# A change to a kernel

A Trainium2 kernel in raw Bass for eight cores. Each change is traced through the code before it is run; then its result is given, and at the end why.

## The inputs

From the reference program:

~~~python
D_MODEL = 1024
BATCH = 8
SEQ = 2048
DEPTH = 1
CHUNK = 64
N_META = 16
Q_BLOCK = 128
D_MIX = D_MODEL
D_POOL = D_MIX // 2
POOL_WINDOWS = (2, 4, 8, 16)
N_POOL_GROUPS = len(POOL_WINDOWS)
POOL_GROUP = D_POOL // N_POOL_GROUPS
N_HEADS = 4
QK_NOPE = 128
QK_ROPE = 64
V_HEAD = 128
D_ATTN = N_HEADS * V_HEAD
Q_LORA = 256
KV_LORA = 128
ROPE_THETA = 10000.0
EPS = 1e-6
SPLIT_POINTS = (D_POOL, 2 * D_POOL, 2 * D_POOL + Q_LORA,
                2 * D_POOL + Q_LORA + KV_LORA,
                2 * D_POOL + Q_LORA + KV_LORA + QK_ROPE)
D_IN = 2 * D_POOL + Q_LORA + KV_LORA + QK_ROPE + D_ATTN
def setup_inputs(seed: int = 0) -> dict:
    key = jax.random.key(seed)
    ks = jax.random.split(key, 16)
    f32 = jnp.float32
    def nrm(k, shape, scale):
        return jax.random.normal(k, shape, f32) * scale
    return {
        "x": nrm(ks[0], (BATCH, SEQ, D_MODEL), 1.0),
        "meta_tokens": nrm(ks[1], (N_META, D_MODEL), 1.0),
        "norm_g": 1.0 + nrm(ks[2], (DEPTH, D_MODEL), 0.02),
        "w_in": nrm(ks[3], (DEPTH, D_MODEL, D_IN), D_MODEL ** -0.5),
        "q_norm_g": 1.0 + nrm(ks[4], (DEPTH, Q_LORA), 0.02),
        "w_q_b": nrm(ks[5], (DEPTH, Q_LORA, N_HEADS * (QK_NOPE + QK_ROPE)), Q_LORA ** -0.5),
        "kv_norm_g": 1.0 + nrm(ks[6], (DEPTH, KV_LORA), 0.02),
        "w_kv_b": nrm(ks[7], (DEPTH, KV_LORA, N_HEADS * (QK_NOPE + V_HEAD)), KV_LORA ** -0.5),
        "pool_w": nrm(ks[8], (DEPTH, N_POOL_GROUPS, POOL_GROUP, POOL_GROUP), POOL_GROUP ** -0.5),
        "pool_scale": 1.0 + nrm(ks[9], (DEPTH, D_POOL), 0.02),
        "w_out": nrm(ks[10], (DEPTH, D_MIX, D_MODEL), D_MIX ** -0.5),
        "final_norm_g": 1.0 + nrm(ks[11], (D_MODEL,), 0.02),
    }
~~~

## The kernel

This version passes the check below. Parts that the changes do not touch are left out, as marked.

~~~python
import numpy as np
from contextlib import ExitStack
import concourse.bass as bass
import concourse.mybir as mybir
from concourse.bass_utils import run_bass_kernel_spmd
F32 = mybir.dt.float32
BF16 = mybir.dt.bfloat16
AF = mybir.ActivationFunctionType
ALU = mybir.AluOpType
D = 1024
NMETA = 16
EPS = 1e-6
SCALE = float((128 + 64) ** -0.5)
WIN = (2, 4, 8, 16)
NP = 8
NT = 16
# ... lines 17 to 34 stand in the diff
        out += [("op", p, i, 0), ("op", p, i, 1), ("ssq", 2 * p + i), ("fin", 2 * p + i)]
# ... lines 36 to 43 stand in the diff
def schedule():
    def latent(p):
        return [e for e in latent_units(p) if e[0] not in ("sq", "xs") or e[1] <= NT]
    ev = [("sq", 0), ("xs", 0), ("xtr", 0), ("sq", 1), ("xs", 1), ("lat", 0), ("sq", 2), ("cn", 0), ("xs", 2),
          ("wa", 0), ("wa", 1), ("ctr", 0)]
# ... lines 49 to 51 left out
    for p in range(NP):
        gates = [("ga", p, 0), ("ga", p, 1), ("pg", p, 0), ("pg", p, 1)]
        rows = []
# ... lines 55 to 60 left out
        steps = attention_steps(p)
        n_units = sum(e[0] in ON_PE for e in fill)
        done, at = 0, 0
        ev += gates[:1] + [("sc", steps[0])] + late[:2] + gates[1:]
        for i, st in enumerate(steps):
# ... lines 66 to 68 left out
            while at < len(fill) and (done < want - 1e-9 or fill[at][0] not in ON_PE):
                done += fill[at][0] in ON_PE
                ev.append(fill[at])
# ... lines 72 to 78 stand in the diff
    ev += late
    ev += [("ot", NP - 1)] + project_units(NP - 1)
    return ev
# ... lines 82 to 88 stand in the diff
    x_d = din("x", (S, D))
    meta_d = din("meta", (NMETA, D))
    wlat_d = din("w_lat", (128, 8, 448))
    wag_d = din("w_ag", (128, 8, 512))
    wpi_d = din("w_pi", (128, 8, 512))
    wpg_d = din("w_pg", (128, 8, 512))
    wqT_d = din("w_qT", (128, 4, 256))
    wkT_d = din("w_kT", (128, 4, 128))
    wqr_d = din("w_qr", (128, 2, 2, 2, 128))
    wv_d = din("w_v", (128, 4, 128))
    poolw_d = din("pool_w", (128, 4, 128))
    wo_d = din("w_o", (128, 8, D))
    gin_d = din("g_in", (128, D))
    gqkv_d = din("g_qkv", (128, 384))
    psc_d = din("p_scale", (128, 4))
# ... lines 104 to 115 stand in the diff
    for e in plan:
        if e[0] == "sc":
            step_no[e[1]] = len(step_no)
    squares, n_sq = {}, 0
    for e in plan:
# ... lines 121 to 138 stand in the diff
        def sb(name, shape, dt, at=None):
            size = (int(np.prod(shape[1:])) * mybir.dt.size(dt) + 63) // 64 * 64
            off = lo[0] if at is None else at
            if at is None:
                lo[0] += size
                assert lo[0] <= nc.sbuf_top, (name, lo[0], nc.sbuf_top)
            return nc.alloc_sbuf_tensor_at(name, list(shape), dt, offset=off)
        wlat = sb("wlat", (128, 8, 448), BF16)
        wag = sb("wag", (128, 8, 512), BF16)
        wpi = sb("wpi", (128, 8, 512), BF16)
        wpg = sb("wpg", (128, 8, 512), BF16)
        wo = sb("wo", (128, 8, D), BF16)
        wabs = sb("wabs", (128, 2, 4, 128), BF16)
        wqr = sb("wqr", (128, 2, 2, 2, 128), BF16)
        wv = sb("wv", (128, 4, 128), BF16)
        wp = sb("wp", (128, 4, 128), BF16)
        ident = sb("ident", (128, 128), BF16)
# ... lines 156 to 159 left out
        rotm = sb("rotm", (128, 128), F32)
# ... lines 161 to 169 stand in the diff
        xs = [sb("xs%d" % i, (128, D), BF16) for i in range(3)]
        sq = sb("sq", (128, D), BF16)
# ... lines 172 to 184 stand in the diff
        sgp = sb("sgp", (128, 4, 256), F32)
        ta = sb("ta", (128, 4, 272), F32)
# ... lines 187 to 194 stand in the diff
        aoT = [sb("aoT%d" % i, (128, 4, 256), BF16) for i in range(2)]
# ... lines 196 to 198 left out
        wqT = sb("wqT", (128, 4, 256), BF16, at=y_at)
        wkT = sb("wkT", (128, 4, 128), BF16, at=y_at + 2048)
# ... lines 201 to 208 left out
        filled = [sem("filled%d" % b) for b in range(NB)]
        emptied = [sem("emptied%d" % b) for b in range(NB)]
# ... lines 211 to 217 stand in the diff
        def xn_of(t):
            if t == 0:
# ... lines 220 to 238 stand in the diff
                if what in seen:
                    return False
                seen.add(what)
                return True
            def after(key):
                b, n = ring[key]
                e.wait_ge(emptied[b], n)
# ... lines 246 to 252 stand in the diff
                        e.wait_ge(emptied[b], n - 1)
                if kind == "xtr":
                    t = ev[1]
                    M = rows_of(t)[0]
                    e.wait_ge(s_xs, t + 1)
                    for c in range(8):
                        ins = e.transpose(out=unit_bf(b)[:, c, 0:M], in_=xs[t % 3][0:M, 128 * c:128 * c + 128],
                                          identity=ident[0:M, 0:M])
                    ins.then_inc(filled[b], 1)
                elif kind == "lat":
                    t = ev[1]
# ... lines 264 to 276 stand in the diff
                    e.wait_ge(s_cn, t + 1)
                    for k in range(4):
                        ins = e.transpose(out=unit_bf(b)[:, k, 0:M], in_=cn[t % 2][0:M, 128 * k:128 * k + 128],
# ... lines 280 to 313 left out
                elif kind == "v":
                    p, k = ev[1:]
                    if first("wv"):
                        e.wait_ge(d_wv, 16)
                    if k == 0:
# ... lines 319 to 342 stand in the diff
                                           rhs=xm[:, c, :], start=(c == 0), stop=(c == 7))
                    ins.then_inc(filled[b], 1)
                elif kind in ("pi", "pg"):
# ... lines 346 to 352 stand in the diff
                                           lhsT=w[:, c, 128 * (2 * k + g):128 * (2 * k + g) + 128],
                                           rhs=xnT[p % 3][:, c, :], start=(c == 0), stop=(c == 7))
                    ins.then_inc(filled[b], 1)
# ... lines 356 to 364 left out
                elif kind == "ot":
                    p = ev[1]
                    e.wait_ge(s_ao, 8 * (p + 1))
                    for h in range(4):
                        for i in range(2):
                            ins = e.transpose(out=unit_bf(b)[:, 2 * h + i, :],
                                              in_=ao[p % 2][:, i, 128 * h:128 * h + 128], identity=ident[:])
                    ins.then_inc(filled[b], 1)
# ... lines 373 to 379 stand in the diff
                    for c in range(8):
                        if c == 4 and first(("attn", p)):
                            after(("ot", p))
                        src = (poT[p % 2][:, c] if c < 4 else aoT[p % 2][:, c - 4])[:, 128 * i:128 * i + 128]
                        ins = e.matmul(bank[:, 0:512], lhsT=src, rhs=wo[:, c, 512 * hf:512 * hf + 512],
# ... lines 385 to 461 stand in the diff
                    t = ev[1]
                    M = rows_of(t)[0]
# ... lines 464 to 468 left out
                elif kind == "xtr":
                    t = ev[1]
                    M = rows_of(t)[0]
                    e.wait_ge(filled[b], n)
                    e.activation(out=xn_of(t), in_=unit_bf(b)[:, :, 0:M], func=AF.Copy).then_inc(emptied[b], 1)
                elif kind == "lat":
# ... lines 475 to 512 stand in the diff
                    e.wait_ge(filled[b], n)
                    if p >= 2:
                        e.wait_ge(s_ao, 8 * (p - 1))
                    e.activation(out=sga[p % 2][:, i, :], in_=bank[:, 0:512], func=AF.Silu).then_inc(emptied[b], 1)
# ... lines 517 to 528 left out
                elif kind == "pg":
                    p, k = ev[1:]
                    e.wait_ge(filled[b], n)
                    if p:
                        b2, n2 = ring["pm", p - 1, k]
                        e.wait_ge(emptied[b2], n2)
# ... lines 535 to 577 stand in the diff
            e.tensor_scalar(out=gqkv[:, 256:384], in0=gqkv[:, 256:384], scalar1=float(128 ** 0.5), scalar2=None,
                            op0=ALU.mult).then_inc(s_gqs, 1)
            e.wait_ge(d_gin, 16)
# ... lines 581 to 587 stand in the diff
                    t = ev[1]
                    M = rows_of(t)[0]
                    if t == 0:
                        e.wait_ge(s_gin, 1)
                    if t >= 3:
                        b2, n2 = ring["xtr", t - 3]
                        e.wait_ge(filled[b2], n2)
                    e.wait_ge(s_rstd, t + 1)
                    e.scalar_tensor_tensor(out=xs[t % 3][0:M, :], in0=xt[t % 3][0:M, :],
                                           scalar=stat[0:M, 2 * t + 1:2 * t + 2], in1=gin[0:M, :],
                                           op0=ALU.mult, op1=ALU.mult).then_inc(s_xs, 1)
                elif kind == "cn":
# ... lines 600 to 606 stand in the diff
                        table = rotm[0:M, :]
# ... lines 608 to 611 left out
                    if t:
                        e.wait_ge(s_cn, t)
                    if t >= 2:
# ... lines 615 to 629 stand in the diff
                        ins = e.tensor_tensor(out=twice[:, :, h, :],
                                              in0=kab[0:M, 0, h, :].unsqueeze(1).broadcast_to([M, 2, 32]),
                                              in1=kab[0:M, 1, 1 - h, :].unsqueeze(1).broadcast_to([M, 2, 32]), op=ALU.add)
                    ins.then_inc(s_cn, 1)
# ... lines 634 to 643 left out
                elif kind == "qr":
# ... lines 645 to 650 left out
                    e.wait_ge(emptied[b], n)
                    e.tensor_tensor(out=qr[p % 3][:, hp, :], in0=tcs[:, 0, :], in1=tcs[:, 1, :],
                                    op=ALU.add).then_inc(s_qr, 1)
                elif kind == "v" and ev[2] == 2:
# ... lines 655 to 696 stand in the diff
                    e.wait_ge(emptied[b2], n2)
                    if p == 0 and k == 0:
                        e.wait_ge(d_psc, 16)
                    e.wait_ge(filled[b], n)
                    for g in range(2):
                        ins = e.scalar_tensor_tensor(out=poT[p % 2][:, 2 * k + g, :], in0=bank[:, 256 * g:256 * g + 256],
                                                     scalar=psc[:, 2 * k + g:2 * k + g + 1], in1=sgp[:, 2 * k + g, :],
                                                     op0=ALU.mult, op1=ALU.mult)
# ... lines 705 to 711 stand in the diff
                            e.wait_ge(emptied[b2], n2)
                        if p >= 2:
                            b2, n2 = ring["ot", p - 2]
                            e.wait_ge(filled[b2], n2)
                    for h in range(2):
                        hd = head_no(p, hp, h)
# ... lines 718 to 759 left out
        def pool(e):
            def weights(out, src, done, k):
                n = 8 // k
                for q in range(k):
                    e.dma_start(out=out[:, n * q:n * q + n, :], in_=src[:, n * q:n * q + n, :]).then_inc(done, 16)
            def root(src, dst, M, add, s_mean, k):
                e.tensor_scalar(out=stat[0:M, dst:dst + 1], in0=stat[0:M, src:src + 1], scalar1=add, scalar2=None,
                                op0=ALU.add).then_inc(s_mean, 1)
                e.wait_ge(s_mean, k + 1)
                return e.tensor_tensor(out=stat[0:M, dst:dst + 1], in0=stat[0:M, dst:dst + 1], in1=cst[0:M, 2:3],
                                       op=ALU.pow)
# ... lines 771 to 788 stand in the diff
                if kind == "sq":
# ... lines 790 to 795 stand in the diff
                    M = rows_of(t)[0]
                    e.wait_ge(s_sq, squares[ev])
                    e.tensor_tensor(out=stat[0:M, c0 + 2:c0 + 4], in0=stat[0:M, c0:c0 + 2], in1=cst[0:M, 0:2],
                                    op=ALU.add).then_inc(s_lms, 1)
# ... lines 800 to 805 stand in the diff
                        e.wait_ge(d_gfin, 16)
                        e.tensor_scalar(out=gfin[:], in0=gfin[:], scalar1=32.0, scalar2=None,
                                        op0=ALU.mult).then_inc(s_gfin, 1)
                    e.wait_ge(s_oss, j + 1)
                    root(SB3 + 2 * j, SB3 + 2 * j + 1, 128, D * EPS, s_oms, j).then_inc(s_ors, 1)
        def sync(e):
            def x_load(t):
                M = rows_of(t)[0]
# ... lines 814 to 868 left out
def make_inputs(inputs, S=2048):
    f = lambda a: np.ascontiguousarray(np.asarray(a, dtype=np.float32))
    L = S + NMETA
# ... lines 872 to 886 left out
    shared = {
# ... lines 888 to 899 left out
        "g_qkv": f(np.broadcast_to(np.concatenate([np.asarray(inputs["q_norm_g"][0]),
                                                   np.asarray(inputs["kv_norm_g"][0])]).reshape(1, 384), (128, 384))),
        "p_scale": f(np.asarray(inputs["pool_scale"][0]).reshape(4, 128).T),
# ... lines 903 to 909 stand in the diff
    for b in range(x.shape[0]):
# ... lines 911 to 915 left out
def kernel(**inputs):
    S = 2048
# ... lines 918 to 923 left out
~~~

## The check

Each version is built for the chip and then run in the instruction-level simulator with its race detector on. The run must end, and the outputs must be finite and agree with the reference within bounds. A version can fail by a data race, a semaphore race, a deadlock, NaN or inf, wrong values, a read of memory that it has not written, or a refusal by the build. The simulator fills memory that was never written with NaN and refuses most reads of bytes that still belong to an earlier tile.

## Change 1, to the kernel above

~~~diff
--- before.py
+++ after.py
@@ -17,18 +17,16 @@
 NB = 3
 def rows_of(t):
     return (NMETA, 0) if t == 0 else (128, NMETA + 128 * (t - 1))
-def kb_range(m):
-    return (0, 80) if m == 0 else (80 + 128 * (m - 1), 80 + 128 * m)
 def attention_steps(p):
-    return [(p, hp, m) for hp in range(2) for m in list(range(2 * p + 1)) + ["e"]]
+    return [(p, hp, d) for hp in range(2) for d in range(p + 1)]
 def latent_units(p):
     a, b = 2 * p + 1, 2 * p + 2
     return [("sq", a + 2), ("xtr", a), ("sq", b + 2), ("xtr", b), ("xs", a + 2), ("lat", a), ("cn", a), ("xs", b + 2),
             ("lat", b), ("ctr", a), ("cn", b), ("v", p, 0), ("ctr", b), ("qr", p, 0), ("v", p, 1), ("qa", p, 0),
             ("qr", p, 1), ("v", p, 2), ("qa", p, 1)]
 def pool_units(p):
-    return [("pi", p, 0), ("pi", p, 1), ("win", p, 0), ("win", p, 1), ("win", p, 2), ("win", p, 3), ("pm", p, 0),
-            ("win", p, 4), ("pm", p, 1)]
+    return [("pi", p, 0), ("pi", p, 1), ("win", p, 0), ("win", p, 1), ("win", p, 2), ("win", p, 3), ("mean", p, 0),
+            ("pm", p, 0), ("mean", p, 1), ("pm", p, 1)]
 def project_units(p):
     out = []
     for i in range(2):
@@ -36,8 +34,6 @@
     return out
 ON_PE = ("xtr", "lat", "ctr", "wa", "qa", "qr", "v", "ga", "pim", "pi", "pg", "pm", "ot", "op")
 AHEAD = 2
-def in_ring(e):
-    return e[0] in ON_PE and e[0] != "lat"
 def merged(*rows):
     keyed = [((i + 0.5) / len(r), n, i, e) for n, r in enumerate(rows) for i, e in enumerate(r)]
     return [k[3] for k in sorted(keyed)]
@@ -72,7 +68,7 @@
                 at += 1
             if i:
                 ev.append(("pv", steps[i - 1]))
-                if steps[i - 1][2] == "e":
+                if steps[i - 1][2] == p:
                     ev.append(("ao",) + steps[i - 1][:2])
         ev += fill[at:]
         late = [("pv", steps[-1]), ("ao", p, 1)]
@@ -82,7 +78,8 @@
 def build_nc(S):
     assert S == 128 * NT
     L = S + NMETA
-    LK = L + 64
+    PAD = 48
+    LK = PAD + L + 64
     nc = bass.Bass("TRN2", target_bir_lowering=False)
     def din(name, shape):
         return nc.dram_tensor(name, list(shape), F32, kind="ExternalInput").ap()
@@ -104,12 +101,12 @@
     gfin_d = din("g_fin", (128, D))
     rot_d = din("rot_t", (128, NP, 768))
     rotm_d = din("rotm_t", (NMETA, 128))
-    id_d = din("ident", (128, 128))
+    id_d = din("ident", (128, 130))
     out_d = nc.dram_tensor("out", [S, D], F32, kind="ExternalOutput").ap()
     plan = schedule()
     ring = {}
     for e in plan:
-        if in_ring(e):
+        if e[0] in ON_PE:
             assert e not in ring, e
             ring[e] = (len(ring) % NB, len(ring) // NB + 1)
     step_no = {}
@@ -121,18 +118,15 @@
         if e[0] in ("sq", "lat"):
             n_sq += 1 if e[0] == "sq" else 2
             squares[e] = n_sq
-    full_no, edge_no = {}, {}
-    for st in step_no:
-        (edge_no if st[2] == "e" else full_no)[st] = len(edge_no if st[2] == "e" else full_no)
-    full_at = {f: step_no[st] for st, f in full_no.items()}
-    edge_at = {f: step_no[st] for st, f in edge_no.items()}
+    edge_no = {st: i for i, st in enumerate(st for st in step_no if st[2] == st[0])}
+    edge_at = {i: step_no[st] for st, i in edge_no.items()}
     xr_order = [e[1] for e in plan if e[0] == "fin"]
     assert xr_order == list(range(NT))
     with ExitStack() as es:
         def sem(name):
             return es.enter_context(nc.semaphore(name))
         banks = [es.enter_context(nc.psum_tensor("bank%d" % i, [128, 512], F32)) for i in range(8)]
-        sbank, obank, lbank, gbank = banks[0:2], banks[2:4], banks[4], banks[5:8]
+        sbank, obank, gbank = banks[0:3], banks[3:5], banks[5:8]
         def unit_bf(b):
             return gbank[b][:].bitcast(BF16).rearrange("p (c m) -> p c m", c=8)
         lo = [(nc.sbuf_base + 63) // 64 * 64]
@@ -161,9 +155,7 @@
         cst = sb("cst", (128, 4), F32)
         stat = sb("stat", (128, 2 * (NT + 1) + 4 * (NT + 1) + 2 * NT), F32)
         SB2, SB3 = 2 * (NT + 1), 6 * (NT + 1)
-        ckvT = sb("ckvT", (128, LK), BF16)
-        krA = sb("krA", (128, LK), BF16)
-        krB = sb("krB", (128, LK), BF16)
+        keys = sb("keys", (128, 2, LK), BF16)
         Vaug = sb("Vaug", (128, NT, 4, 130), BF16)
         Vedge = sb("Vedge", (128, AHEAD + 1, 4, 130), BF16)
         xt = [sb("xt%d" % i, (128, D), F32) for i in range(3)]
@@ -172,13 +164,14 @@
         xm = sb("xm", (128, 8, NMETA), BF16)
         xnT = [sb("xnT%d" % i, (128, 8, 256), BF16) for i in range(3)]
         cn = [sb("cn%d" % i, (128, 512), BF16) for i in range(2)]
+        lraw = [sb("lraw%d" % i, (128, 448), F32) for i in range(2)]
         kab = sb("kab", (128, 2, 2, 32), F32)
         cqT = [sb("cqT%d" % i, (128, 2, 256), BF16) for i in range(2)]
         qa = [sb("qa%d" % i, (128, 2, 2, 256), BF16) for i in range(AHEAD + 1)]
         rot = [sb("rot%d" % i, (128, 768), F32) for i in range(2)]
         tcs_at = lo[0]
         tcs = sb("tcs", (128, 2, 256), F32)
-        ident_f = sb("ident_f", (128, 128), F32, at=tcs_at)
+        ident_f = sb("ident_f", (128, 130), F32, at=tcs_at)
         qr = [sb("qr%d" % i, (128, 2, 256), BF16) for i in range(AHEAD + 1)]
         sga = [sb("sga%d" % i, (128, 2, 512), F32) for i in range(2)]
         pin = sb("pin", (128, 4, 272), F32)
@@ -187,8 +180,7 @@
         tb = sb("tb", (128, 3, 272), F32)
         pld = sb("pld", (128, 4, 256), BF16)
         poT = [sb("poT%d" % i, (128, 4, 256), BF16) for i in range(2)]
-        pTb = [sb("pTb%d" % i, (128, 512), BF16) for i in range(3)]
-        pTe = [sb("pTe%d" % i, (128, 2, 128), BF16) for i in range(2)]
+        pTb = [sb("pTb%d" % i, (128, 512), BF16) for i in range(4)]
         pTd = [sb("pTd%d" % i, (128, 2, 2, 128), BF16) for i in range(2)]
         rden = sb("rden", (128, 8), F32)
         ao = [sb("ao%d" % i, (128, 2, 512), BF16) for i in range(2)]
@@ -211,7 +203,7 @@
         s_cst, s_kz, s_ones, s_pz = sem("s_cst"), sem("s_kz"), sem("s_ones"), sem("s_pz")
         s_ident, s_gqs, s_gin, s_gfin, s_kab = sem("s_ident"), sem("s_gqs"), sem("s_gin"), sem("s_gfin"), sem("s_kab")
         s_sq, s_ms, s_rstd, s_xs = sem("s_sq"), sem("s_ms"), sem("s_rstd"), sem("s_xs")
-        s_lat, s_lms, s_lrs, s_lfree, s_cn = sem("s_lat"), sem("s_lms"), sem("s_lrs"), sem("s_lfree"), sem("s_cn")
+        s_lms, s_lrs, s_cn = sem("s_lms"), sem("s_lrs"), sem("s_cn")
         s_qr, s_win, s_pld, s_halo = sem("s_qr"), sem("s_win"), sem("s_pld"), sem("s_halo")
         s_sc, s_ex, s_pv, s_rd, s_ao = sem("s_sc"), sem("s_ex"), sem("s_pv"), sem("s_rd"), sem("s_ao")
         s_oss, s_oms, s_ors, s_fin = sem("s_oss"), sem("s_oms"), sem("s_ors"), sem("s_fin")
@@ -220,19 +212,23 @@
                 return xm[:, :, :]
             i = (t - 1) % 2
             return xnT[(t - 1) // 2 % 3][:, :, 128 * i:128 * i + 128]
-        def key_place(buf, t):
+        def key_place(t):
             if t == 0:
-                return buf[:, 0:NMETA]
-            lo_ = NMETA + 256 * ((t - 1) // 2) + 64 * ((t - 1) % 2)
-            return buf[:, lo_:lo_ + 256].rearrange("q (s k) -> q s k", s=2)[:, :, 0:64]
-        def edge_keys(buf, p):
-            return buf[:, 144 + 256 * p:272 + 256 * p]
+                return keys[:, :, PAD:64]
+            lo_ = 64 + 256 * ((t - 1) // 2) + 64 * ((t - 1) % 2)
+            return keys[:, :, lo_:lo_ + 256].rearrange("q b (s k) -> q b s k", s=2)[:, :, :, 0:64]
+        def key_block(m):
+            return slice(128 * m, 128 * m + 128)
+        def edge(p):
+            return slice(192 + 256 * p, 320 + 256 * p)
         def head_no(p, hp, h):
             return 4 * p + 2 * hp + h
         def o_ap(p, hp, h, i, lo_, hi_):
             return obank[h][:, 130 * i + lo_:130 * i + hi_]
-        def p_full(st):
-            return pTb[full_no[st] % 3]
+        def s_bank(st, h):
+            return sbank[(2 * step_no[st] + h) % 3]
+        def p_of(st, h):
+            return pTb[(2 * step_no[st] + h) % 4]
         def pe(e):
             seen = set()
             def first(what):
@@ -246,7 +242,7 @@
             e.wait_ge(s_ident, 1)
             for ev in plan:
                 kind = ev[0]
-                if in_ring(ev):
+                if kind in ON_PE:
                     b, n = ring[ev]
                     bank = gbank[b]
                     if n > 1:
@@ -264,13 +260,11 @@
                     M = rows_of(t)[0]
                     after(("xtr", t))
                     if first("wlat"):
-                        e.wait_ge(d_wlat, 64)
-                    if t:
-                        e.wait_ge(s_lfree, t)
+                        e.wait_ge(d_wlat, 32)
                     for c in range(8):
-                        ins = e.matmul(lbank[0:M, 0:448], lhsT=xn_of(t)[:, c, :], rhs=wlat[:, c, :],
+                        ins = e.matmul(bank[0:M, 0:448], lhsT=xn_of(t)[:, c, :], rhs=wlat[:, c, :],
                                        start=(c == 0), stop=(c == 7))
-                    ins.then_inc(s_lat, 1)
+                    ins.then_inc(filled[b], 1)
                 elif kind == "ctr":
                     t = ev[1]
                     M = rows_of(t)[0]
@@ -319,24 +313,20 @@
                         after(("ctr", 2 * p + 1))
                     elif k == 1:
                         after(("ctr", 2 * p + 2))
-                    if k < 2:
-                        k0, k1 = kb_range(2 * p + k)
-                        keys, M = ckvT[:, k0:k1], k1 - k0
-                    else:
-                        keys, M = edge_keys(ckvT, p), 128
-                    e.matmul(bank[0:M, 0:512], lhsT=keys, rhs=wv[:].rearrange("q h d -> q (h d)"),
+                    which = key_block(2 * p + k) if k < 2 else edge(p)
+                    e.matmul(bank[:, 0:512], lhsT=keys[:, 0, which], rhs=wv[:].rearrange("q h d -> q (h d)"),
                              start=True, stop=True).then_inc(filled[b], 1)
                 elif kind == "ga":
                     p, i = ev[1:]
                     if first("wag"):
-                        e.wait_ge(d_wag, 64)
+                        e.wait_ge(d_wag, 32)
                     for c in range(8):
                         ins = e.matmul(bank[:, 0:512], lhsT=xn_of(2 * p + 1 + i)[:, c, :], rhs=wag[:, c, :],
                                        start=(c == 0), stop=(c == 7))
                     ins.then_inc(filled[b], 1)
                 elif kind == "pim":
                     if first("wpi"):
-                        e.wait_ge(d_wpi, 64)
+                        e.wait_ge(d_wpi, 32)
                     for g in range(4):
                         for c in range(8):
                             ins = e.matmul(bank[:, 16 * g:16 * g + 16], lhsT=wpi[:, c, 128 * g:128 * g + 128],
@@ -346,7 +336,7 @@
                     p, k = ev[1:]
                     w, d = (wpi, d_wpi) if kind == "pi" else (wpg, d_wpg)
                     if first("w" + kind):
-                        e.wait_ge(d, 64)
+                        e.wait_ge(d, 32)
                     for g in range(2):
                         for c in range(8):
                             ins = e.matmul(bank[:, 256 * g:256 * g + 256],
@@ -373,7 +363,7 @@
                 elif kind == "op":
                     p, i, hf = ev[1:]
                     if first("wo"):
-                        e.wait_ge(d_wo, 128)
+                        e.wait_ge(d_wo, 64)
                     if first(("pool", p)):
                         after(("pm", p, 0))
                         after(("pm", p, 1))
@@ -385,77 +375,65 @@
                                        start=(c == 0), stop=(c == 7))
                     ins.then_inc(filled[b], 1)
                 elif kind == "sc":
-                    p, hp, m = st = ev[1]
+                    p, hp, d = st = ev[1]
                     i = step_no[st]
-                    s = sbank[i % 2]
                     if first(("q", p, hp)):
                         after(("qa", p, hp))
                         e.wait_ge(s_qr, 2 * p + hp + 1)
-                        if p == 0:
-                            e.wait_ge(s_kz, 2)
-                    if i >= 2:
-                        e.wait_ge(s_ex, i - 1)
-                    if m != "e":
-                        k0, k1 = kb_range(m)
-                        M = k1 - k0
-                        e.matmul(s[0:M, 0:512], lhsT=ckvT[:, k0:k1],
-                                 rhs=qa[p % 3][:, hp].rearrange("q h t -> q (h t)"), start=True, stop=False)
-                        e.matmul(s[0:M, 0:256], lhsT=krA[:, k0:k1], rhs=qr[p % 3][:, hp, :], start=False, stop=False)
-                        ins = e.matmul(s[0:M, 256:512], lhsT=krB[:, k0:k1], rhs=qr[p % 3][:, hp, :],
-                                       start=False, stop=True)
+                    if first("pads"):
+                        e.wait_ge(s_kz, 1)
+                    qn = [qa[p % 3][:, hp, h, :] for h in range(2)]
+                    qh = [qr[p % 3][64 * h:64 * h + 64, hp, :] for h in range(2)]
+                    parts = [(slice(0, 256), key_block(2 * d), lambda q: q)]
+                    if d < p:
+                        parts.append((slice(256, 512), key_block(2 * d + 1), lambda q: q))
                     else:
-                        k0, k1 = kb_range(2 * p + 1)
-                        e.matmul(s[:, 0:256], lhsT=ckvT[:, k0:k1], rhs=qa[p % 3][:, hp, :, 128:256],
-                                 start=True, stop=False)
-                        e.matmul(s[:, 0:128], lhsT=krA[:, k0:k1], rhs=qr[p % 3][:, hp, 128:256],
-                                 start=False, stop=False)
-                        e.matmul(s[:, 128:256], lhsT=krB[:, k0:k1], rhs=qr[p % 3][:, hp, 128:256],
-                                 start=False, stop=True)
-                        late_q = qa[p % 3][:, hp].rearrange("q h (s t) -> q h s t", s=2)[:, :, :, 64:128]
-                        late_r = qr[p % 3][:, hp].rearrange("q (s t) -> q s t", s=2)[:, :, 64:128]
-                        e.matmul(s[:, 256:512], lhsT=edge_keys(ckvT, p), rhs=late_q, start=True, stop=False)
-                        e.matmul(s[:, 256:384], lhsT=edge_keys(krA, p), rhs=late_r, start=False, stop=False)
-                        ins = e.matmul(s[:, 384:512], lhsT=edge_keys(krB, p), rhs=late_r, start=False, stop=True)
+                        parts.append((slice(256, 384), key_block(2 * p + 1), lambda q: q[:, 128:256]))
+                        parts.append((slice(384, 512), edge(p),
+                                      lambda q: q.rearrange("q (s t) -> q s t", s=2)[:, :, 64:128]))
+                    for h in range(2):
+                        if 2 * i + h >= 3:
+                            e.wait_ge(s_ex, 2 * i + h - 2)
+                        for k, (cols, which, of) in enumerate(parts):
+                            e.matmul(s_bank(st, h)[:, cols], lhsT=keys[:, 0, which], rhs=of(qn[h]), start=(k == 0),
+                                     stop=False, skip_group_check=True)
+                    for k, (cols, which, of) in enumerate(parts):
+                        for h in range(2):
+                            ins = e.matmul(s_bank(st, h)[:, cols], lhsT=keys[64 * h:64 * h + 64, 1, which], rhs=of(qh[h]),
+                                           start=False, stop=True, skip_group_check=True)
                     ins.then_inc(s_sc, 1)
                 elif kind == "pv":
-                    p, hp, m = st = ev[1]
-                    if m == 0:
-                        for h in range(2):
-                            hd = head_no(p, hp, h)
-                            if hd >= 2:
-                                e.wait_ge(s_ao, 2 * (hd - 1))
-                    if m == 0 and first("ones"):
-                        e.wait_ge(s_ones, 2)
-                    if m == 2 * p and hp == 0:
-                        after(("v", p, 0))
-                    if m == "e" and hp == 0:
-                        after(("v", p, 1))
-                        after(("v", p, 2))
-                    e.wait_ge(s_ex, 1 + step_no[st])
-                    if m != "e":
-                        k0, k1 = kb_range(m)
-                        M = k1 - k0
-                        for h in range(2):
+                    p, hp, d = st = ev[1]
+                    if first("ones"):
+                        e.wait_ge(s_ones, 3)
+                    if d == p and hp == 0:
+                        for k in range(3):
+                            after(("v", p, k))
+                    for h in range(2):
+                        hd = head_no(p, hp, h)
+                        if d == 0 and hd >= 2:
+                            e.wait_ge(s_ao, 2 * (hd - 1))
+                        e.wait_ge(s_ex, 2 * step_no[st] + h + 1)
+                        pt = p_of(st, h)
+                        for k in range(2 if d < p else 1):
                             for i in range(2):
                                 ins = e.matmul(o_ap(p, hp, h, i, 0, 129),
-                                               lhsT=p_full(st)[0:M, 256 * h + 128 * i:256 * h + 128 * i + 128],
-                                               rhs=Vaug[0:M, m, 2 * hp + h, 0:129], start=(m == 0 and i == 0),
-                                               stop=False, skip_group_check=True)
-                    else:
-                        x = edge_no[st] % 2
-                        for h in range(2):
-                            e.matmul(o_ap(p, hp, h, 1, 0, 129), lhsT=pTe[x][:, h, :],
+                                               lhsT=pt[:, 256 * k + 128 * i:256 * k + 128 * i + 128],
+                                               rhs=Vaug[:, 2 * d + k, 2 * hp + h, 0:129],
+                                               start=(d == 0 and k == 0 and i == 0), stop=False, skip_group_check=True)
+                        if d == p:
+                            e.matmul(o_ap(p, hp, h, 1, 0, 129), lhsT=pt[:, 256:384],
                                      rhs=Vaug[:, 2 * p + 1, 2 * hp + h, 0:129], start=False, stop=False,
                                      skip_group_check=True)
                             for i in range(2):
-                                ins = e.matmul(o_ap(p, hp, h, i, 0, 129), lhsT=pTd[x][:, h, i, :],
+                                ins = e.matmul(o_ap(p, hp, h, i, 0, 129), lhsT=pTd[edge_no[st] % 2][:, h, i, :],
                                                rhs=Vedge[:, p % 3, 2 * hp + h, 0:129], start=False, stop=True,
                                                skip_group_check=True)
-                    ins.then_inc(s_pv, 1)
+                        ins.then_inc(s_pv, 1)
         def act(e):
             for ev in plan:
                 kind = ev[0]
-                if in_ring(ev):
+                if kind in ON_PE:
                     b, n = ring[ev]
                     bank = gbank[b]
                 if kind == "sq":
@@ -475,38 +453,35 @@
                     t = ev[1]
                     M = rows_of(t)[0]
                     c0 = SB2 + 4 * t
-                    e.wait_ge(s_lat, t + 1)
+                    e.wait_ge(filled[b], n)
+                    if t >= 2:
+                        e.wait_ge(s_cn, t - 1)
+                    e.activation(out=lraw[t % 2][0:M, :], in_=bank[0:M, 0:448], func=AF.Copy).then_inc(emptied[b], 1)
+                    e.wait_ge(emptied[b], n)
                     e.wait_ge(s_sq, squares[ev] - 2)
-                    e.activation(out=sq[0:M, 0:256], in_=lbank[0:M, 0:256], func=AF.Square,
+                    e.activation(out=sq[0:M, 0:256], in_=lraw[t % 2][0:M, 0:256], func=AF.Square,
                                  accum_out=stat[0:M, c0:c0 + 1]).then_inc(s_sq, 1)
-                    e.activation(out=sq[0:M, 256:384], in_=lbank[0:M, 256:384], func=AF.Square,
+                    e.activation(out=sq[0:M, 256:384], in_=lraw[t % 2][0:M, 256:384], func=AF.Square,
                                  accum_out=stat[0:M, c0 + 1:c0 + 2]).then_inc(s_sq, 1)
                 elif kind == "ctr":
                     t = ev[1]
                     M = rows_of(t)[0]
                     e.wait_ge(filled[b], n)
-                    if t == 0:
-                        e.wait_ge(s_kz, 2)
-                    else:
+                    if t:
                         i = (t - 1) % 2
                         e.activation(out=cqT[(t - 1) // 2 % 2][:, :, 128 * i:128 * i + 128], in_=unit_bf(b)[:, 0:2, :],
                                      func=AF.Copy)
-                    def part(k, rows):
-                        cols = unit_bf(b)[rows, k, 0:M]
-                        return cols if t == 0 else cols.rearrange("q (s k) -> q s k", s=2)
-                    top, low = slice(0, 64), slice(64, 128)
-                    e.activation(out=key_place(ckvT, t), in_=part(2, slice(0, 128)), func=AF.Copy)
-                    e.activation(out=key_place(krA, t)[top], in_=part(3, top), func=AF.Copy)
-                    e.activation(out=key_place(krB, t)[low], in_=part(3, low), func=AF.Copy).then_inc(emptied[b], 1)
+                    new = unit_bf(b)[:, 2:4, 0:M]
+                    if t:
+                        new = new.rearrange("q b (s k) -> q b s k", s=2)
+                    e.activation(out=key_place(t), in_=new, func=AF.Copy).then_inc(emptied[b], 1)
                 elif kind == "v" and ev[2] < 2:
                     p, k = ev[1:]
-                    k0, k1 = kb_range(2 * p + k)
-                    M = k1 - k0
                     e.wait_ge(filled[b], n)
                     if p == 0 and k == 0:
-                        e.wait_ge(s_ones, 2)
-                    e.activation(out=Vaug[0:M, 2 * p + k, :, 0:128],
-                                 in_=bank[0:M, 0:512].rearrange("q (h d) -> q h d", h=4),
+                        e.wait_ge(s_ones, 3)
+                    e.activation(out=Vaug[:, 2 * p + k, :, 0:128],
+                                 in_=bank[:, 0:512].rearrange("q (h d) -> q h d", h=4),
                                  func=AF.Copy).then_inc(emptied[b], 1)
                 elif kind == "ga":
                     p, i = ev[1:]
@@ -535,43 +510,34 @@
                     e.activation(out=sgp[:, 2 * k:2 * k + 2, :], in_=bank[:, 0:512].rearrange("q (g t) -> q g t", g=2),
                                  func=AF.Silu).then_inc(emptied[b], 1)
                 elif kind == "sc":
-                    p, hp, m = st = ev[1]
+                    p, hp, d = st = ev[1]
                     i = step_no[st]
-                    s = sbank[i % 2]
                     e.wait_ge(s_sc, i + 1)
-                    if m != "e":
-                        k0, k1 = kb_range(m)
-                        M = k1 - k0
-                        f = full_no[st]
-                        if f >= 3:
-                            e.wait_ge(s_pv, full_at[f - 3] + 1)
-                        e.activation(out=p_full(st)[0:M, :], in_=s[0:M, 0:512], func=AF.Exp,
-                                     scale=SCALE).then_inc(s_ex, 1)
-                    else:
-                        d = edge_no[st]
-                        if d >= 2:
-                            e.wait_ge(s_pv, edge_at[d - 2] + 1)
+                    for h in range(2):
+                        if i >= 2:
+                            e.wait_ge(s_pv, 2 * (i - 2) + h + 1)
+                        s, pt = s_bank(st, h), p_of(st, h)
+                        if d < p:
+                            e.activation(out=pt[:, :], in_=s[:, 0:512], func=AF.Exp, scale=SCALE).then_inc(s_ex, 1)
+                            continue
+                        x = edge_no[st]
+                        if x < 2:
+                            e.wait_ge(s_pz, 2)
                         else:
-                            e.wait_ge(s_pz, 2)
-                        e.activation(out=pTe[d % 2][:], in_=s[:, 0:256].rearrange("q (h t) -> q h t", h=2),
-                                     func=AF.Exp, scale=SCALE)
-                        diag = s[:, 256:512].rearrange("q (h s t) -> q h s t", h=2, s=2)
+                            e.wait_ge(s_pv, 2 * edge_at[x - 2] + h + 1)
+                        e.activation(out=pt[:, 0:384], in_=s[:, 0:384], func=AF.Exp, scale=SCALE)
                         for i2 in range(2):
                             r = slice(64 * i2, 64 * i2 + 64)
-                            ins = e.activation(out=pTd[d % 2][r, :, i2, 64:128], in_=diag[r, :, i2, :], func=AF.Exp,
-                                               scale=SCALE)
+                            ins = e.activation(out=pTd[x % 2][r, h, i2, 64:128],
+                                               in_=s[r, 384 + 64 * i2:448 + 64 * i2], func=AF.Exp, scale=SCALE)
                         ins.then_inc(s_ex, 1)
         def dve(e):
-            wins = [0]
-            def linked(ins):
-                ins.then_inc(s_win, 1)
-                wins[0] += 1
-            e.memset(krA[64:128, 0:L], 0.0).then_inc(s_kz, 1)
-            e.memset(krB[0:64, 0:L], 0.0).then_inc(s_kz, 1)
-            e.memset(Vaug[:, :, :, 128:130], 1.0).then_inc(s_ones, 1)
+            e.memset(Vaug[:, 1:NT, :, 128:130], 1.0).then_inc(s_ones, 1)
             e.memset(Vedge[:, :, :, 128:130], 1.0).then_inc(s_ones, 1)
             e.wait_ge(d_ident, 16)
-            e.tensor_copy(out=ident[:], in_=ident_f[:]).then_inc(s_ident, 1)
+            e.tensor_copy(out=ident[:], in_=ident_f[:, 0:128]).then_inc(s_ident, 1)
+            e.tensor_copy(out=Vaug[:, 0, :, 128:130],
+                          in_=ident_f[:, 128:130].unsqueeze(1).broadcast_to([128, 4, 2])).then_inc(s_ones, 1)
             e.wait_ge(d_gqkv, 16)
             e.tensor_scalar(out=gqkv[:, 0:256], in0=gqkv[:, 0:256], scalar1=16.0, scalar2=None,
                             op0=ALU.mult).then_inc(s_gqs, 1)
@@ -581,7 +547,7 @@
             e.tensor_scalar(out=gin[:], in0=gin[:], scalar1=32.0, scalar2=None, op0=ALU.mult).then_inc(s_gin, 1)
             for ev in plan:
                 kind = ev[0]
-                if in_ring(ev):
+                if kind in ON_PE:
                     b, n = ring[ev]
                     bank = gbank[b]
                 if kind == "xs":
@@ -600,7 +566,9 @@
                     t = ev[1]
                     M = rows_of(t)[0]
                     c0 = SB2 + 4 * t
-                    e.wait_ge(s_sq, squares["lat", t])
+                    b2, n2 = ring["lat", t]
+                    e.wait_ge(emptied[b2], n2)
+                    raw = lraw[t % 2][0:M]
                     if t == 0:
                         e.wait_ge(d_rotm, 16)
                         e.wait_ge(s_gqs, 2)
@@ -615,15 +583,15 @@
                         b2, n2 = ring["ctr", t - 2]
                         e.wait_ge(filled[b2], n2)
                     e.tensor_tensor(out=kab[0:M].rearrange("q a h r -> q a (h r)"),
-                                    in0=lbank[0:M, 384:448].unsqueeze(1).broadcast_to([M, 2, 64]),
+                                    in0=raw[:, 384:448].unsqueeze(1).broadcast_to([M, 2, 64]),
                                     in1=table.rearrange("q (a r) -> q a r", a=2), op=ALU.mult).then_inc(s_kab, 1)
                     e.wait_ge(s_lrs, t + 1)
-                    e.scalar_tensor_tensor(out=cn[t % 2][0:M, 0:256], in0=lbank[0:M, 0:256],
+                    e.scalar_tensor_tensor(out=cn[t % 2][0:M, 0:256], in0=raw[:, 0:256],
                                            scalar=stat[0:M, c0 + 2:c0 + 3], in1=gqkv[0:M, 0:256],
                                            op0=ALU.mult, op1=ALU.mult)
-                    e.scalar_tensor_tensor(out=cn[t % 2][0:M, 256:384], in0=lbank[0:M, 256:384],
+                    e.scalar_tensor_tensor(out=cn[t % 2][0:M, 256:384], in0=raw[:, 256:384],
                                            scalar=stat[0:M, c0 + 3:c0 + 4], in1=gqkv[0:M, 256:384],
-                                           op0=ALU.mult, op1=ALU.mult).then_inc(s_lfree, 1)
+                                           op0=ALU.mult, op1=ALU.mult)
                     twice = cn[t % 2][0:M, 384:512].rearrange("q (c h r) -> q c h r", c=2, h=2)
                     e.wait_ge(s_kab, t + 1)
                     for h in range(2):
@@ -655,42 +623,19 @@
                     p = ev[1]
                     e.wait_ge(filled[b], n)
                     if p == 0:
-                        e.wait_ge(s_ones, 2)
+                        e.wait_ge(s_ones, 3)
                     e.tensor_copy(out=Vedge[:, p % 3, :, 0:128],
                                   in_=bank[:, 0:512].rearrange("q (h d) -> q h d", h=4)).then_inc(emptied[b], 1)
-                elif kind == "win":
+                elif kind == "mean":
                     p, k = ev[1:]
-                    if k == 0:
-                        for kk in range(2):
-                            b2, n2 = ring["pi", p, kk]
-                            e.wait_ge(emptied[b2], n2)
-                        if p:
-                            e.wait_ge(s_pld, 4 * p)
-                        linked(e.tensor_tensor(out=ta[:, :, 1:272], in0=pin[:, :, 1:272], in1=pin[:, :, 0:271],
-                                               op=ALU.add))
-                    elif k == 1:
-                        e.wait_ge(s_win, wins[0])
-                        linked(e.tensor_tensor(out=tb[:, :, 3:272], in0=ta[:, 1:4, 3:272], in1=ta[:, 1:4, 1:270],
-                                               op=ALU.add))
-                    elif k == 2:
-                        e.wait_ge(s_win, wins[0])
-                        linked(e.tensor_tensor(out=ta[:, 2:4, 7:272], in0=tb[:, 1:3, 7:272], in1=tb[:, 1:3, 3:268],
-                                               op=ALU.add))
-                        e.wait_ge(s_win, wins[0])
-                        linked(e.tensor_tensor(out=tb[:, 2, 15:272], in0=ta[:, 3, 15:272], in1=ta[:, 3, 7:264],
-                                               op=ALU.add))
-                    else:
-                        e.wait_ge(s_win, wins[0])
-                        if p:
-                            b2, n2 = ring["pm", p - 1, 1]
-                            e.wait_ge(filled[b2], n2)
-                        for g in ((0, 1) if k == 3 else (2, 3)):
-                            e.scalar_tensor_tensor(out=pld[:, g, :], in0=(tb[:, g - 1, 16:272] if g % 2 else ta[:, g, 16:272]),
-                                                   scalar=1.0 / WIN[g], in1=pin[:, g, 16:272], op0=ALU.mult,
-                                                   op1=ALU.subtract).then_inc(s_pld, 1)
-                        if k == 4:
-                            e.wait_ge(s_pld, 4 * p + 4)
-                            e.tensor_copy(out=pin[:, :, 0:16], in_=pin[:, :, 256:272]).then_inc(s_halo, 1)
+                    e.wait_ge(s_win, 4 * p + (2, 4)[k])
+                    if p:
+                        b2, n2 = ring["pm", p - 1, 1]
+                        e.wait_ge(filled[b2], n2)
+                    for g in (2 * k, 2 * k + 1):
+                        e.scalar_tensor_tensor(out=pld[:, g, :], in0=(tb[:, g - 1, 16:272] if g % 2 else ta[:, g, 16:272]),
+                                               scalar=1.0 / WIN[g], in1=pin[:, g, 16:272], op0=ALU.mult,
+                                               op1=ALU.subtract).then_inc(s_pld, 1)
                 elif kind == "pm":
                     p, k = ev[1:]
                     b2, n2 = ring["pg", p, k]
@@ -705,7 +650,7 @@
                     ins.then_inc(emptied[b], 1)
                 elif kind == "ao":
                     p, hp = ev[1:]
-                    e.wait_ge(s_pv, edge_at[edge_no[p, hp, "e"]] + 1)
+                    e.wait_ge(s_pv, 2 * step_no[p, hp, p] + 2)
                     if hp == 0:
                         for i in range(2):
                             b2, n2 = ring["ga", p, i]
@@ -771,18 +716,8 @@
             e.memset(cst[:, 0:1], 256 * EPS).then_inc(s_cst, 1)
             e.memset(cst[:, 1:2], 128 * EPS).then_inc(s_cst, 1)
             e.memset(cst[:, 2:4], -0.5).then_inc(s_cst, 1)
-            weights(wlat, wlat_d, d_wlat, 4)
-            e.dma_start(out=wqT[:], in_=wqT_d).then_inc(d_wqT, 16)
-            e.dma_start(out=wkT[:], in_=wkT_d).then_inc(d_wkT, 16)
-            e.dma_start(out=wqr[:], in_=wqr_d).then_inc(d_wqr, 16)
-            e.dma_start(out=wv[:], in_=wv_d).then_inc(d_wv, 16)
-            weights(wag, wag_d, d_wag, 4)
-            for x in range(2):
-                e.memset(pTd[x][:], 0.0).then_inc(s_pz, 1)
-            weights(wpg, wpg_d, d_wpg, 4)
-            weights(wpi, wpi_d, d_wpi, 4)
-            e.dma_start(out=wp[:], in_=poolw_d).then_inc(d_wp, 16)
-            weights(wo, wo_d, d_wo, 8)
+            weights(wlat, wlat_d, d_wlat, 2)
+            e.memset(keys[:, :, 0:PAD], 0.0).then_inc(s_kz, 1)
             e.wait_ge(s_cst, 3)
             for ev in plan:
                 kind = ev[0]
@@ -790,6 +725,25 @@
                     t = ev[1]
                     e.wait_ge(s_sq, squares[ev])
                     root(2 * t, 2 * t + 1, rows_of(t)[0], D * EPS, s_ms, t).then_inc(s_rstd, 1)
+                    if t == 0:
+                        e.dma_start(out=wqT[:], in_=wqT_d).then_inc(d_wqT, 16)
+                        e.dma_start(out=wkT[:], in_=wkT_d).then_inc(d_wkT, 16)
+                    elif t == 1:
+                        e.dma_start(out=wqr[:], in_=wqr_d).then_inc(d_wqr, 16)
+                        e.dma_start(out=wv[:], in_=wv_d).then_inc(d_wv, 16)
+                    elif t == 2:
+                        for x in range(2):
+                            e.memset(pTd[x][:], 0.0).then_inc(s_pz, 1)
+                        weights(wag, wag_d, d_wag, 2)
+                    elif t == 3:
+                        weights(wpg, wpg_d, d_wpg, 2)
+                    elif t == 4:
+                        weights(wpi, wpi_d, d_wpi, 2)
+                        e.dma_start(out=wp[:], in_=poolw_d).then_inc(d_wp, 16)
+                    elif t in (5, 6):
+                        c = 4 * (t - 5)
+                        for x in (c, c + 2):
+                            e.dma_start(out=wo[:, x:x + 2, :], in_=wo_d[:, x:x + 2, :]).then_inc(d_wo, 16)
                 elif kind == "lat":
                     t = ev[1]
                     c0 = SB2 + 4 * t
@@ -800,6 +754,28 @@
                     e.wait_ge(s_lms, t + 1)
                     e.tensor_tensor(out=stat[0:M, c0 + 2:c0 + 4], in0=stat[0:M, c0 + 2:c0 + 4], in1=cst[0:M, 2:4],
                                     op=ALU.pow).then_inc(s_lrs, 1)
+                elif kind == "win":
+                    p, k = ev[1:]
+                    if k == 0:
+                        for i in range(2):
+                            b2, n2 = ring["pi", p, i]
+                            e.wait_ge(emptied[b2], n2)
+                        if p:
+                            e.wait_ge(s_pld, 4 * p)
+                        ins = e.tensor_tensor(out=ta[:, :, 1:272], in0=pin[:, :, 1:272], in1=pin[:, :, 0:271], op=ALU.add)
+                    else:
+                        e.wait_ge(s_win, 4 * p + k)
+                    if k == 1:
+                        ins = e.tensor_tensor(out=tb[:, :, 3:272], in0=ta[:, 1:4, 3:272], in1=ta[:, 1:4, 1:270], op=ALU.add)
+                    elif k == 2:
+                        ins = e.tensor_tensor(out=ta[:, 2:4, 7:272], in0=tb[:, 1:3, 7:272], in1=tb[:, 1:3, 3:268],
+                                              op=ALU.add)
+                    elif k == 3:
+                        ins = e.tensor_tensor(out=tb[:, 2, 15:272], in0=ta[:, 3, 15:272], in1=ta[:, 3, 7:264], op=ALU.add)
+                    ins.then_inc(s_win, 1)
+                elif kind == "mean" and ev[2] == 1:
+                    e.wait_ge(s_pld, 4 * ev[1] + 4)
+                    e.tensor_copy(out=pin[:, :, 0:16], in_=pin[:, :, 256:272]).then_inc(s_halo, 1)
                 elif kind == "ssq":
                     j = ev[1]
                     if j == 0:
@@ -903,7 +879,7 @@
         "g_fin": f(np.broadcast_to(np.asarray(inputs["final_norm_g"]).reshape(1, D), (128, D))),
         "rot_t": f(np.concatenate([cos_f, sin_f, by_row], axis=2)),
         "rotm_t": f(tok[:NMETA]),
-        "ident": np.eye(128, dtype=np.float32),
+        "ident": f(np.concatenate([np.eye(128), np.tile(np.arange(128)[:, None] >= 48, (1, 2))], axis=1)),
     }
     x = np.asarray(inputs["x"], dtype=np.float32)
     maps = []
~~~

### Trace

1. Hunks in order.
 - `attention_steps`: one step per (p, hp, d), d = 0..p. `pool_units`: windows win 0..3, then `mean` 0 and 1. `in_ring` goes, so "lat" joins the ring.
 - `PAD = 48`, `LK = 2176`; ident input is 128×130.
 - `sbank` 3 banks, `obank` 2, `gbank` 3; `lbank` gone.
 - `keys` replaces `ckvT/krA/krB`; `lraw` is new; `pTb` 4 buffers, `pTe` gone.
 - PE: new waits and matmuls in lat, v, sc, pv; weight counts 32/64.
 - ACT: lat copies first; ctr makes one key write; exp runs per head.
 - DVE: memsets of `krA/krB` removed, `Vaug` block 0 ones come from ident; cn reads `lraw`; mean replaces win.
 - Pool: `keys` pad memset, weight DMAs spread over "sq" events, window sums and halo copy.

2. Key columns. t=0 writes 48..63. t=1: `lo_` = 64, so 64..127 and 192..255. t=2: `lo_` = 128, so 128..191 and 256..319. t=16: `lo_` = 64+1792+64 = 1920, view end 2176 = LK, so 1920..1983 and 2048..2111. Everything from 48 to 2111 is written. The last block 15 is 1920..2047 and `edge(7)` is 1984..2111. Old places were these minus 48 (edge 144 against 192, block 1 at 80 against 128), so the meaning is unchanged. Shapes: `unit_bf(b)[:, 2:4, 0:M]` as [128,2,2,64] matches `key_place`.

3. Do the 48 pad keys alter the softmax? `e.memset(keys[:, :, 0:PAD], 0.0)` zeroes both planes, so the scores are 0 and exp gives 1. V of a zero key is 0, and the denominator column of `Vaug[:, 0]` comes from ident columns 128..129, which are 0 below row 48 and 1 above. The contribution is nil.

4. Is the pad memset ordered before its first reader? `v(0,0)` reads `keys[:, 0, 0:128]` and waits on `d_wv` and `after(("ctr", 1))`; the `s_kz` wait stands in "sc", possibly later. The memset, however, precedes `root` for t=0 on Pool. That `root` increments `s_mean` and `s_rstd` on completion; DVE xs waits on `s_rstd`, and xtr, lat, cn, ctr and v follow. The Trainium skill's GPSIMD page says each core takes the next instruction after its own share, and completion needs all eight cores with writes drained. So completion of `root` covers the memset. ACT's meta write at 48..63 is disjoint. Ordered, though not by `s_kz`.

5. Score banks. Unit u = 2i+h uses bank u%3. PE waits `s_ex` ≥ u-2 from u = 3: exps 0..u-3 done. For i=1, h=1: u=3, bank 0, wait 1, which is the exp of unit 0. ACT increments once per head in both branches. Exp(i) waits `s_pv` ≥ 2(i-2)+h+1, freeing `pTb[u%4]`. The visible append of pv(i-1) puts pv(i-2) earlier in the plan; the exact line of later "sc" appends is left out.

6. Score accumulation. Only part k=0 has start, clearing the bank's bits; the parts at 256 (and 384) find clear bits and overwrite. Rotary parts then add on the same columns. The second plane holds the rotary key twice, as `twice` writes it for c=0,1, so rows 64h pair with `qr` rows 64h, and operand start partitions agree. Could two row tiles hit one bank at once? The Trainium skill's PSUM page forbids that. The inner loop alternates h: row tile 0 always writes head 0's bank, row tile 64 head 1's, and these differ since u and u+1 differ mod 3. In the next step head 1 takes the bank that head 0 had, and PE's `s_ex` wait comes first: that exp had waited for the score matmuls. No collision follows.

7. pv. For p=0, d=0=p: block 0 starts the group with i=0 and i=1 overwrites clear bits; then block 1 for i=1, then the edge. For p=3, d=1: k=0,1 add `Vaug[:, 2]` and `[:, 3]`. Diagonal d=p takes block 2p, 2p+1 for cols 256..383, and `pTd`. The exp fills `pTd[r, h, i2, 64:128]` from columns 384+64·i2, the late queries of tile i2. Its zeros: `s_pz` ≥ 2 on the first two edges, set at sq 2 in the prologue; later reuse waits on `edge_at[x - 2]`. The accumulator wait `s_ao` ≥ 2(hd-1) covers head hd-2. "ao" waits 2·step+2, both heads.

8. lat in the ring. The copy to `lraw[t % 2]` waits `s_cn` ≥ t-1, so cn(t-2) has finished reading; through `s_sq` and `s_lrs` the same wait covers ACT's own squares. ACT then waits `emptied[b]` ≥ n before squaring. DVE waits `emptied` of lat t, so its `raw` is complete. The removed `s_sq` wait in cn is not needed here: the statistics arrive through `s_lrs`, and the squares and cn now both read `lraw` in SBUF, no longer one PSUM bank. Dropped `s_lfree` is replaced by the ring wait. Every consumer waits on earlier plan events, or on a producer in its own event that does not wait for it, so no cycle appears here.

9. Windows on Pool. `s_win` gains 4 per p; win k waits 4p+k for k = 1, 2 and 3. Mean 0 at 4p+2 reads `ta[:, 0]`, `tb[:, 0]`, untouched by win 2 (`ta[:, 2:4]`) and win 3 (`tb[:, 2]`). Mean 1 waits 4p+4. Reuse of `ta` waits `s_pld` ≥ 4p. The halo copy waits `s_pld` ≥ 4p+4. Does the next win 0 see the halo? It waits on `emptied` of pi; the pi evacuation and the pim writer are left out, but `s_halo` still rises once per p, after every reader of `pin`. Operands are SBUF fp32, legal for this engine.

10. Weights. Two DMAs give 32 for wlat, wag, wpg, wpi; wo has 2+2 DMAs, 64; all waits agree. Could Pool issue too late? wqT, wqr, wv and wag come at sq 0..2 in the prologue. wpg and wpi are at sq 3, 4, which `latent_units(0)` holds; attention for p=0 needs that list's units, so it should precede the gates. wo is at sq 5, 6 from `latent_units(1)`. The place of "pim" is left out.

11. Ones: `s_ones` has three increments and the waits say 3. `ident_f` at 520 bytes stays inside the 2048 of `tcs`; DVE's reads of it are covered before its first `tcs` use by DVE's own wait `s_gqs` ≥ 2 in cn(0). SBUF: three 4288-byte buffers become 8704, `lraw` adds 3584, `pTb`/`pTe` cancel, so the total falls by 576 bytes.

12. No fault was reached. The riskiest access is the read of pad columns by `v(0,0)`, closed by `root(...)` with `s_rstd` issued after the memset. Residual doubt lies with the left-out placement of pim and the pi waits. The forecast is that the check will be passed.

Verdict before the run: it passes the check (chance of passing: 81 in 100).

### Result

The version passed the check.

## Why change 1 passed

A near version deadlocked:

~~~text
DeadlockException: Deadlock detected!
simulate(): machine quiescent with 5 timeline(s) still parked — deadlock:
  Core 0: PL waits for DVE, DVE waits for PL.
  Core 0: PL is stuck at I-5530 (EventSemaphore, just before kernel.py:775): s_pld (Sem151) is 0 and must be >= 4. DVE I-4693 (TensorScalarPtr, kernel.py:635) would add 1, but comes 7 instructions after I-4686, where DVE is stuck; 31 more instructions would add to it.
  Core 0: DVE is stuck at I-4686 (EventSemaphore, just before kernel.py:588): s_lrs (Sem147) is 6 and must be >= 7. PL I-5535 (TensorTensor, kernel.py:754) would add 1, but comes 5 instructions after I-5530, where PL is stuck; 10 more instructions would add to it.
[cut]
~~~

From that version to this one:

~~~diff
--- before.py
+++ after.py
@@ -26,5 +26,6 @@
             ("qr", p, 1), ("v", p, 2), ("qa", p, 1)]
 def pool_units(p):
-    return [("pi", p, 0), ("pi", p, 1), ("win", p), ("mean", p, 0), ("pm", p, 0), ("mean", p, 1), ("pm", p, 1)]
+    return [("pi", p, 0), ("pi", p, 1), ("win", p, 0), ("win", p, 1), ("win", p, 2), ("win", p, 3), ("mean", p, 0),
+            ("pm", p, 0), ("mean", p, 1), ("pm", p, 1)]
 def project_units(p):
     out = []
@@ -755,22 +756,24 @@
                                     op=ALU.pow).then_inc(s_lrs, 1)
                 elif kind == "win":
-                    p = ev[1]
-                    for k in range(2):
-                        b2, n2 = ring["pi", p, k]
-                        e.wait_ge(emptied[b2], n2)
-                    if p:
-                        e.wait_ge(s_pld, 4 * p)
-                    e.tensor_tensor(out=ta[:, :, 1:272], in0=pin[:, :, 1:272], in1=pin[:, :, 0:271],
-                                    op=ALU.add).then_inc(s_win, 1)
-                    e.wait_ge(s_win, 4 * p + 1)
-                    e.tensor_tensor(out=tb[:, :, 3:272], in0=ta[:, 1:4, 3:272], in1=ta[:, 1:4, 1:270],
-                                    op=ALU.add).then_inc(s_win, 1)
-                    e.wait_ge(s_win, 4 * p + 2)
-                    e.tensor_tensor(out=ta[:, 2:4, 7:272], in0=tb[:, 1:3, 7:272], in1=tb[:, 1:3, 3:268],
-                                    op=ALU.add).then_inc(s_win, 1)
-                    e.wait_ge(s_win, 4 * p + 3)
-                    e.tensor_tensor(out=tb[:, 2, 15:272], in0=ta[:, 3, 15:272], in1=ta[:, 3, 7:264],
-                                    op=ALU.add).then_inc(s_win, 1)
-                    e.wait_ge(s_pld, 4 * p + 4)
+                    p, k = ev[1:]
+                    if k == 0:
+                        for i in range(2):
+                            b2, n2 = ring["pi", p, i]
+                            e.wait_ge(emptied[b2], n2)
+                        if p:
+                            e.wait_ge(s_pld, 4 * p)
+                        ins = e.tensor_tensor(out=ta[:, :, 1:272], in0=pin[:, :, 1:272], in1=pin[:, :, 0:271], op=ALU.add)
+                    else:
+                        e.wait_ge(s_win, 4 * p + k)
+                    if k == 1:
+                        ins = e.tensor_tensor(out=tb[:, :, 3:272], in0=ta[:, 1:4, 3:272], in1=ta[:, 1:4, 1:270], op=ALU.add)
+                    elif k == 2:
+                        ins = e.tensor_tensor(out=ta[:, 2:4, 7:272], in0=tb[:, 1:3, 7:272], in1=tb[:, 1:3, 3:268],
+                                              op=ALU.add)
+                    elif k == 3:
+                        ins = e.tensor_tensor(out=tb[:, 2, 15:272], in0=ta[:, 3, 15:272], in1=ta[:, 3, 7:264], op=ALU.add)
+                    ins.then_inc(s_win, 1)
+                elif kind == "mean" and ev[2] == 1:
+                    e.wait_ge(s_pld, 4 * ev[1] + 4)
                     e.tensor_copy(out=pin[:, :, 0:16], in_=pin[:, :, 256:272]).then_inc(s_halo, 1)
                 elif kind == "ssq":
~~~

The easiest place to break is the halo copy now on Pool. `e.wait_ge(s_pld, 4 * ev[1] + 4)` waits for DVE's `mean` work, while DVE's `cn` waits for Pool's `s_lrs`. PE, ACT, DVE and Pool each walk one `plan` in order, so a wait among them cannot close such a cycle when its producer's event stands no later in the plan and, inside one event, the producer does not wait for the waiter.

The near version broke that. Its `("win", p)` event held `e.wait_ge(s_pld, 4 * p + 4)`, although the two `mean` events that raise `s_pld` come later. The message shows the result. Pool stands at I-5530 with `s_pld` 0, needing 4. DVE stands at I-4686 with `s_lrs` 6, needing 7, 7 instructions before I-4693, which would add to `s_pld`. Pool's I-5535, which would raise `s_lrs`, comes 5 instructions after I-5530. Each blocks the work the other needs.

Here the wait and copy sit under `elif kind == "mean" and ev[2] == 1:`. Pool has then issued every earlier `lat`, and DVE can reach both means. The split into four `win` events spreads the sums over the plan. No run shows whether the split alone matters (not run).

Before the change, the sums and the halo copy ran on DVE, where the copy followed its own means, so no other engine was held. The rule comes from the code and the message.

On a chip. No chip run of this version is shown, and a pass in the simulator leaves that open.

The trace in hindsight. The forecast was right. No single step decided it: steps 4 to 9 took up the data hazards. The real deadlock risk was touched only by step 8's general "no cycle appears here" and step 9's `s_pld` count. Neither placed the halo wait against the `mean` events in Pool's queue.

The recounts hold: the last key view ends at 2176, unit 3 waits `s_ex` 1, `s_ones` gets 3, SBUF falls by 576 bytes.

Steps 5, 9 and 10 rested partly on left-out lines: the later "sc" appends, the pi evacuation and the place of "pim". The pass settles these doubts for the simulator only.

To carry over. When work moves to another in-order engine that follows the same plan, check that each of its waits sits at or after the plan event whose instructions raise the semaphore. Counts that agree do not show this.
